# A change to a kernel

A Trainium2 kernel in raw Bass. Each change is traced through the code before it is run; then its result is given, and at the end why.

## The inputs

From the reference program:

~~~python
D_MODEL = 1024
BATCH = 1
SEQ = 256
DEPTH = 2
N_MIXERS = 2
N_POOL_LAYERS = (DEPTH + 1) // 2
N_MLA_LAYERS = DEPTH // 2
POOL_WINDOWS = (2, 4, 8, 16)
N_POOL_GROUPS = len(POOL_WINDOWS)
POOL_GROUP = D_MODEL // N_POOL_GROUPS
N_HEADS = D_MODEL // 128
QK_NOPE_DIM = 128
QK_ROPE_DIM = 64
V_HEAD_DIM = 128
Q_LORA_RANK = 3 * D_MODEL // 8
KV_LORA_RANK = D_MODEL // 8
QK_HEAD_DIM = QK_NOPE_DIM + QK_ROPE_DIM
ROPE_THETA = 10000.0
Q_BLOCK = 128
D_FF = ((8 * D_MODEL // 3 + 255) // 256) * 256
RMS_EPS = 1e-6
DEPTH_2 = 1
MEM_LEN = 256
NSA_HEADS = 8
NSA_KV_HEADS = 2
NSA_HEAD_DIM = 64
NSA_REP = NSA_HEADS // NSA_KV_HEADS
CMP_BLOCK = 32
CMP_STRIDE = 16
SEL_BLOCK = 64
N_SELECT = 16
WINDOW = 512
NSA_WIDTH = NSA_HEADS * NSA_HEAD_DIM
KV_WIDTH = NSA_KV_HEADS * NSA_HEAD_DIM
GMLP_WIDTH = 256
GMLP_GROUPS = 4
GMLP_CHUNK = 128
CONV_WIDTH = 256
CONV_TAPS = 31
MIX_WIDTH = NSA_WIDTH + GMLP_WIDTH + CONV_WIDTH
IN_WIDTH = sum(IN_SPLITS)
XATTN_HEADS = 4
D_FF_2 = 2816
def setup_inputs(seed=0):
    out = dict(first_inputs(seed))
    for name, value in second_inputs(seed + 1).items():
        if name != "x":
            out[name + "_2"] = value
    return out
def setup_inputs(seed=0):
    import zlib
    import numpy as np
    out = dict(_drawn_inputs(seed))
    spreads = {}
    factors = {'norm_mix': 2.823,
     'norm_ffn': 2.699,
     'pool_scale': 2.942,
     'mla_q_norm': 8.0,
     'mla_kv_norm': 8.0,
     'mix_norm_g_2': 3.068,
     'gmlp_ln_g_2': 8.0,
     'gmlp_ln_b_2': 8.0,
     'gmlp_bs_2': 8.0,
     'conv_dw_b_2': 3.306,
     'conv_ln_g_2': 5.937,
     'conv_ln_b_2': 7.751,
     'mix_out_g_2': 3.68,
     'xattn_norm_g_2': 8.0,
     'mem_norm_g_2': 8.0,
     'ffn_norm_g_2': 4.936,
     'ffn_dw_b_2': 5.005,
     'final_norm_g_2': 2.894}
    for name, (base, spread) in spreads.items():
        noise = np.random.default_rng([zlib.crc32(name.encode()), seed]).standard_normal(out[name].shape)
        drawn = base * np.exp(spread * noise) if base else spread * noise
        out[name] = __import__('jax').numpy.asarray(drawn.astype(out[name].dtype))
    for name, factor in factors.items():
        out[name] = (out[name] * factor).astype(out[name].dtype)
    return out
~~~

## The kernel

This version passes the check below. Parts that the changes do not touch are left out, as marked.

~~~python
from contextlib import ExitStack
import numpy as np
import concourse.bass as bass
from concourse import mybir
F32 = mybir.dt.float32
F32R = mybir.dt.float32r
I32 = mybir.dt.int32
ACT = mybir.ActivationFunctionType
ALU = mybir.AluOpType
AX = mybir.AxisListType
P = 128
SEQ = 256
NT = SEQ // P
D = 1024
KD = D // P
# ... lines 16 to 26 left out
ROPE = 64
# ... lines 28 to 35 left out
NSA_HEADS = 8
DH = 64
GROUPS = 2
REP = NSA_HEADS // GROUPS
NSA_SCALE = float(DH) ** -0.5
CMP_BLOCK = 32
CMP_STRIDE = 16
NCMP = (SEQ - CMP_BLOCK) // CMP_STRIDE + 1
CMP_KT = CMP_BLOCK * DH // P
GW = 256
GG = 4
CW_ = 256
TAPS = 31
PAD = TAPS - 1
XHEADS = 4
QUERY_BANK = (5, 1, 0, 1)
XHD = D // XHEADS
XSCALE = float(XHD) ** -0.5
# ... lines 54 to 62 stand in the diff
C_QN, C_KVN = 32, 35
C_MIXN, C_MOUT, C_XN, C_MEMN, C_FN2 = 36, 44, 52, 60, 68
C_CDB = 76
C_CDW = 78
C_PE = C_CDW + 2 * TAPS
# ... lines 68 to 72 left out
K_ID = 0
K_MASK = K_ID + P
# ... lines 75 to 82 stand in the diff
    c[:, K_ID:K_ID + P] = np.eye(P, dtype=np.float32)
    causal = np.where(np.arange(P)[None, :] <= np.arange(P)[:, None], 0.0, NEG).astype(np.float32)
# ... lines 85 to 87 left out
    end = np.arange(NCMP) * CMP_STRIDE + CMP_BLOCK - 1
    ok = (end[None, None, :] <= t[:, :, None]).transpose(1, 0, 2).reshape(P, NT * NCMP)
    c[:, K_CB:K_CB + NT * NCMP] = np.where(ok, 0.0, NEG)
    c[:, K_C01:K_C01 + NT * NCMP] = ok
# ... lines 92 to 99 stand in the diff
        for tok in range(SEQ):
            lo = max(0, tok - win + 1)
# ... lines 102 to 173 left out
def build(nc, w, consts, bands, out):
    blocks = weight_blocks(w)
    names = [b[0] for b in blocks]
    at = {name: names.index(name) for name in names}
# ... lines 178 to 188 left out
    with ExitStack() as ctx:
        def sb(name, shape, dt=F32):
            return ctx.enter_context(nc.sbuf_tensor(name, shape, dt))
        def sem(name):
            return ctx.enter_context(nc.semaphore(name))
# ... lines 194 to 199 left out
        mh = sb("mh", [P, KD, SEQ], F32R)
        ml = sb("ml", [P, KD, SEQ], F32R)
# ... lines 202 to 207 left out
        con = sb("con", [P, NCONST])
# ... lines 209 to 224 left out
        def at_(name, shape, dt=F32, off=None):
            if off is not None:
                cursor[0] = off
            n = 4
            for d in shape[1:]:
                n *= d
            t = nc.alloc_sbuf_tensor_at(name, shape, dt, offset=base + cursor[0])
            cursor[0] += (n + 31) // 32 * 32
            assert cursor[0] <= REGION - 32, (name, cursor[0])
            return t
# ... lines 235 to 257 left out
        XN = 9 * D * 4
# ... lines 259 to 273 left out
        qt = at_("qt", [P, REP, SEQ], off=0)
        kvc = at_("kvc", [P, 2, SEQ])
        vsw = at_("vsw", [P, NT, 2 * P])
        x4 = at_("x4", [P, 2, GROUPS, SEQ])
        fl = at_("fl", [P, 2, CMP_KT, GROUPS, NCMP])
        cw1 = at_("cw1", [P, 2, CMP_KT, DH])
# ... lines 280 to 286 stand in the diff
        gate = at_("gate", [P, NT, 24])
        glf = at_("glf", [24, SEQ])
        acc2 = at_("acc2", [P, HALF])
        yn = at_("yn", [P, NT, D], off=XN)
        e1 = at_("e1", [P, HALF])
# ... lines 292 to 298 stand in the diff
        lst = at_("lst", [P, 64])
        x4_flat = x4[:, :, :, :].rearrange("p a g s -> p (a g s)")
        vg, uu = [x4_flat[:, i * HALF:(i + 1) * HALF].rearrange("p (t c) -> p t c", t=NT) for i in range(2)]
        pct = kvc[:, 0, :]
        ws = acc2[:, :]
        cm = [cw1[:, 0, :, :].rearrange("p k d -> p (k d)")[:, 240 * i:240 * i + 240] for i in range(4)]
# ... lines 305 to 308 left out
        bank = [ctx.enter_context(nc.psum_tensor(f"bank{i}", [P, HALF], F32)) for i in range(8)]
# ... lines 310 to 342 left out
        z_out, ksw_zero = sem("z_out"), sem("ksw_zero")
        z_params = sem("z_params")
        z_ws, ws_loaded, ws_cut = sem("z_ws"), sem("ws_loaded"), sem("ws_cut")
# ... lines 346 to 352 stand in the diff
                                                        sem("vn_done"), sem("mix_mm"), sem("gy_done"))
        ycs_t, cvln_done, cv_a, cy_done = sem("ycs_t"), sem("cvln_done"), sem("cv_a"), sem("cy_done")
        sc_mm, cm_e, pc_done, pc_t, pc_out = (sem("sc_mm"), sem("cm_e"), sem("pc_done"), sem("pc_t"),
                                             sem("pc_out"))
        mask_cut, acc_out, y_nsa = sem("mask_cut"), sem("acc_out"), sem("y_nsa")
        o_cmp, comp_in = sem("o_cmp"), sem("comp_in")
        n_mm, n_max, n_exp, n_t, n_out = sem("n_mm"), sem("n_max"), sem("n_exp"), sem("n_t"), sem("n_out")
        o_all, y_sq, y_rs, y_scaled = sem("o_all"), sem("y_sq"), sem("y_rs"), sem("y_scaled")
# ... lines 361 to 378 left out
        def _(sp):
            def load(n):
                _, _, parts = blocks[n]
                if n >= 3:
                    sp.wait_ge(hi_done, n - 2)
                    sp.wait_ge(lo_done, n - 2)
                for v, (ks, cs_), src in parts:
                    sp.dma_start(v(raw[n % 3])[:, ks, cs_], src).then_inc(raw_full[n % 3], 32 // len(parts))
            def ffn(layer):
# ... lines 388 to 390 left out
                def load_gu(s, j, n):
                    slot = raw[s][:, :].rearrange("p (k h c) -> p k h c", k=KD, h=2)
                    sp.wait_ge(hi_done, n - 2)
# ... lines 394 to 397 left out
                def load_d(s, j, m):
                    if not isinstance(m, int) or m >= 3:
                        sp.wait_ge(d_lo, m - 2)
                    sp.dma_start(draw[s][:, :], dn[bass.ds(j * P, P), :]).then_inc(d_full[s], 16)
                for j in range(3):
                    load_gu((n0 + j) % 3, j, n0 + j)
                sp.wait_ge(region_free, layer + 1)
# ... lines 405 to 413 left out
            for t in range(NT):
                sp.dma_start(xt[:, t, :], x_dram[:, t, :]).then_inc(x_loaded, 16)
# ... lines 416 to 431 left out
            def load_rows(part, signal):
                for i, r, src in part:
                    sp.dma_start(prow[i][r:r + src.shape[0], :], src).then_inc(signal, 16)
            load_rows(rows[:EARLY_ROWS], rows_loaded)
            sp.dma_start(memt[:, :, :], mem_dram).then_inc(mem_loaded, 16)
            load_rows(rows[EARLY_ROWS:], late_rows_loaded)
            n = 1
            while n < NB:
                if names[n].startswith("ffn"):
# ... lines 441 to 446 stand in the diff
                for c in range(2):
                    cs_ = slice(c * HALF, (c + 1) * HALF)
                    sp.wait_ge(scaled, NT + 2 * t + c + 1)
                    sp.dma_start(out_dram[:, t, cs_], xn[:, t, cs_]).then_inc(stored, 16)
            sp.wait_ge(stored, 16 * 2 * NT)
        @block.scalar
        def _(act):
            junk_writer = [None]
            def junk_for(signal, count, width):
                if junk_writer[0] is not None:
                    act.wait_ge(*junk_writer[0])
                junk_writer[0] = (signal, count)
                return junk[:, 0:width]
# ... lines 460 to 470 left out
            def squares(q, src, ready, first):
                for t in range(NT):
                    for c in range(2):
                        if ready is not None:
                            act.wait_ge(ready, first + 2 * t + c)
                        act.activation(junk_for(sq_done, 4 * q + 2 * t + c + 1, HALF),
                                       src[:, t, c * HALF:(c + 1) * HALF], ACT.Square, scale=ROOT_D,
                                       accum_out=ss[:, q, t, c:c + 1]).then_inc(sq_done, 1)
# ... lines 479 to 485 left out
            def mem_block(i):
                n = at[f"mem{i}"]
                act.wait_ge(block_used, n + 1)
                src = bank[7][:, :].rearrange("p (a s) -> p a s", a=2)
                if i < 4:
                    dst = km[:, 2 * i:2 * i + 2, :]
                else:
                    dst = vm[:, :, (i - 4) * 256:(i - 3) * 256]
                act.activation(dst, src, ACT.Copy).then_inc(mem_out, 1)
            def after(name):
                hi(at[name] + 3)
            def ffn(layer, before):
# ... lines 498 to 502 left out
                def step(j, i, jj):
# ... lines 504 to 510 left out
                    if layer == 2:
                        for half, dst in ((0, cg[s]), (1, cu[s])):
                            c2 = C_DW + 2 * NF2 + half * STEPS
                            cb = C_DW + 3 * NF2 + half * STEPS
                            act.activation(dst[:, :], b[:, half * SEQ:(half + 1) * SEQ], ACT.Identity,
                                           scale=col[:, bass.ds(j + c2, 1)],
# ... lines 517 to 551 left out
            act.dma_start(posi[:, :], w["positions"].rearrange("a (t p) -> p (a t)", p=P),
                          allow_slow_non_contiguous=True).then_inc(pos_loaded, 16)
# ... lines 554 to 588 left out
            for t in range(NT):
                act.activation(junk_for(mla_sq, t + 1, QLR), ds[:, t, 0:QLR], ACT.Square,
                               accum_out=mst[:, 0, 0, t:t + 1]).then_inc(mla_sq, 1)
# ... lines 592 to 596 left out
            for t in range(NT):
                act.activation(junk_for(mla_sq, t + 3, KVR), ds[:, t, QLR:QLR + KVR], ACT.Square,
                               accum_out=mst[:, 0, 1, t:t + 1]).then_inc(mla_sq, 1)
            after("down2")
            for f in range(4):
                act.wait_ge(cq_t, f // 2 + 1)
                act.activation(xh[:, f, :], bank[4 + f // 2][:, (f % 2) * SEQ:(f % 2 + 1) * SEQ], ACT.Copy,
                               scale=col[:, C_QN + f:C_QN + f + 1]).then_inc(cq_hi, 1)
# ... lines 605 to 676 left out
            act.activation(wst[:, :, :].rearrange("p g t -> p (g t)"), bank[0][:, :], ACT.Copy).then_inc(ws_out, 1)
            act.wait_ge(block_used, at["z_ksw"] + 1)
            act.wait_ge(ksw_zero, 1)
            for g in range(GROUPS):
                rows_ = slice(g * DH, (g + 1) * DH)
                ins = act.activation(ksw[rows_, g, :, :].rearrange("p a s -> p (a s)"), bank[6][rows_, :], ACT.Copy)
            ins.then_inc(z_out, 1)
            after("z_ksw")
            def nsa_exp(b, g):
                t, br, j0, n = BATCHES[b]
                keys = (t + 1) * P
                act.wait_ge(n_max, b + 1)
                if b >= 1:
                    act.wait_ge(n_t, 2 * (b - 1) + g + 1)
                for j in range(n):
                    h = g * REP + j0 + j
                    act.activation(s2[g][:, j * keys:(j + 1) * keys], bank[g][:, j * keys:(j + 1) * keys], ACT.Exp,
                                   scale=NSA_SCALE, bias=nst[:, 1, t, br, h:h + 1],
                                   accum_out=nst[:, 2, t, br, h:h + 1]).then_inc(n_exp, 1)
            def nsa_pt(b, g):
                act.wait_ge(n_t, 2 * b + g + 1)
                if b >= 1:
                    act.wait_ge(o_all, 2 * (b - 1) + g + 1)
                act.activation(p2[g], bank[6][:, :], ACT.Copy).then_inc(n_out, 1)
            def gelu_square(i):
                act.wait_ge(block_used, at[("z_v", "z_u")[i]] + 1)
                act.wait_ge(*((hc_done, 1) if i == 0 else (gz_d, 3)))
                act.activation(e1[:, :], bank[3][:, :], ACT.Square).then_inc(gz_a, 1)
            def gelu_tanh(i):
                act.wait_ge(gz_d, 3 * i + 2)
                act.activation(e1[:, :], e2[:, :], ACT.Tanh, scale=GELU_S).then_inc(gz_a, 1)
            nsa_exp(0, 0)
            act.wait_ge(block_used, at["z_vsw"] + 1)
            act.activation(vsw[:, :, :].rearrange("p a s -> p (a s)"), bank[7][:, :], ACT.Copy).then_inc(z_out, 1)
            after("z_vsw")
            nsa_exp(0, 1)
            act.wait_ge(block_used, at["z_gl"] + 1)
            act.activation(glf[:, :], bank[3][0:24, 0:SEQ], ACT.Tanh, scale=0.5).then_inc(gl_a, 1)
# ... lines 715 to 724 stand in the diff
            nsa_pt(0, 1)
            nsa_exp(1, 1)
            gelu_square(0)
            nsa_pt(1, 0)
# ... lines 729 to 733 left out
            act.wait_ge(cmp_mm, 1)
            hs = bank[2][0:DH, 0:60]
            act.activation(hg[:, 0, :], hs, ACT.Square).then_inc(cmp_a, 1)
            act.wait_ge(cmp_d, 2)
            act.activation(hg[:, 1, :], hg[:, 2, :], ACT.Tanh, scale=GELU_S).then_inc(cmp_a, 1)
            nsa_pt(2, 0)
            nsa_exp(3, 0)
            gelu_square(1)
            nsa_pt(2, 1)
            gelu_tanh(1)
# ... lines 744 to 792 stand in the diff
            split_t(7, xh, C_XN, 0)
            after(f"wout{WOUT_ORDER[3]}")
            def x_q(h):
                act.wait_ge(block_used, at[f"xq{h}"] + 1)
                act.activation(qx[:, 2 * h:2 * h + 2, :].rearrange("p a s -> p (a s)"), bank[QUERY_BANK[h]][:, :], ACT.Copy) \
# ... lines 798 to 835 left out
        def _(dve):
# ... lines 837 to 977 left out
            def after(name):
                lo(at[name] + 3)
# ... lines 980 to 1078 left out
            for i in range(2, 4):
                if i == 2:
                    dve.wait_ge(v_mm, 3)
                else:
                    dve.wait_ge(block_used, at["ukv"] + 1)
# ... lines 1084 to 1117 left out
            residual(2, block_used, at["wo3"] + 1)
            dve.sem_inc(region_free, 1)
            norm(4, 4, C_FFN + 8)
            after("wo3")
            ffn(1, "mem3")
# ... lines 1123 to 1130 stand in the diff
            split_t(5, xh, xl, C_MIXN, 0)
            after("mem5")
            times_rstd()
            after("z_a")
            dve.wait_ge(z_out, 1)
# ... lines 1136 to 1139 left out
            def conv(first, last):
                for k, c in VECTOR_TAPS[first:last]:
                    tap = col[:, C_CDW + 2 * k + c:C_CDW + 2 * k + c + 1]
                    if k == 0:
                        ins = dve.tensor_scalar(yc[:, 0, :], hc[:, 0, 0:SEQ], tap, col[:, C_CDB:C_CDB + 1],
                                                ALU.mult, ALU.add)
                    else:
                        if (k - 1, c) in VECTOR_TAPS:
                            dve.wait_ge(cv_tap, VECTOR_TAPS.index((k - 1, c)) + 1)
                        else:
                            dve.wait_ge(cv_tap_pool, k)
                        ins = dve.scalar_tensor_tensor(out=yc[:, c, :], in0=hc[:, c, k:k + SEQ], scalar=tap,
                                                       in1=yc[:, c, :], op0=ALU.mult, op1=ALU.add)
                    ins.then_inc(cv_tap, 1)
            def nsa_max(b):
                t, br, j0, n = BATCHES[b]
                dve.wait_ge(n_mm, b + 1)
                for g in range(GROUPS):
                    a = g * REP + j0
                    ins = dve.tensor_reduce(nst[:, 0, t, br, a:a + n], bank[g][:, :].rearrange("p (j s) -> p j s", j=n),
                                            AX.X, ALU.max)
                then(ins)
                top, bias = [nst[:, i, t, br, :].rearrange("p (g j) -> p g j", g=GROUPS)[:, :, j0:j0 + n] for i in (0, 1)]
                dve.tensor_scalar(bias, top, -NSA_SCALE, None, ALU.mult).then_inc(n_max, 1)
            def gelu_in(i):
                dve.wait_ge(gz_a, 2 * i + 1)
                dve.tensor_scalar(e3[:, :], e1[:, :], GELU_C, 1.0, ALU.mult, ALU.add).then_inc(gz_d, 1)
                dve.wait_ge(gz_d, 3 * i + 1)
                dve.tensor_tensor(e2[:, :], e3[:, :], bank[3][:, :], ALU.mult).then_inc(gz_d, 1)
            def gelu_out(i):
                dve.wait_ge(gz_a, 2 * i + 2)
                dve.scalar_tensor_tensor(out=(vg, uu)[i], in0=e1[:, :].rearrange("p (t c) -> p t c", t=NT), scalar=1.0,
                                         in1=bank[3][:, :].rearrange("p (t c) -> p t c", t=NT), op0=ALU.add,
                                         op1=ALU.mult).then_inc(gz_d, 1)
                dve.wait_ge(gz_d, 3 * i + 3)
            gv = gate[:, :, :].rearrange("p t (h b) -> p t b h", b=3)
            def acc_evict(t, br):
                dve.wait_ge(o_all, (2, 4, 8, 12)[2 * t + br])
                r = nst[:, 3, t, br, :]
                then(dve.reciprocal(r, nst[:, 2, t, br, :]))
                then(dve.tensor_tensor(r, r, gv[:, t, 1 + br, :], ALU.mult))
                r = r.rearrange("p (h d) -> p h d", d=1).to_broadcast([P, NSA_HEADS, DH])
                dst = (yn[:, t, 0:HALF], acc2[:, :])[br]
                dve.tensor_tensor(dst.rearrange("p (h d) -> p h d", d=DH),
                                  bank[4 + br][:, :].rearrange("p (h d) -> p h d", d=DH), r, ALU.mult) \
                   .then_inc(acc_out, 1)
                if br == 1:
                    dve.wait_ge(acc_out, 2 * t + 2)
                    return dve.tensor_tensor(yn[:, t, 0:HALF], yn[:, t, 0:HALF], acc2[:, :], ALU.add)
            def comp_add(t):
                dve.wait_ge(o_cmp, t + 1)
# ... lines 1191 to 1197 left out
            conv(12, 18)
            after("z_ksw")
            nsa_max(0)
            conv(18, 24)
# ... lines 1202 to 1212 stand in the diff
                              [list(x4[:, a, :, :].ap[0]), [2, CMP_KT], [SEQ, GROUPS], [CMP_STRIDE, NCMP]])
                pe_ = col[:, C_PE + a * CMP_KT:C_PE + (a + 1) * CMP_KT]
                pe_ = bass.AP(pe_.tensor, pe_.offset, [list(pe_.ap[0]), [1, CMP_KT], [0, GROUPS], [0, NCMP]])
# ... lines 1216 to 1222 stand in the diff
            for t in range(NT):
                dve.bn_stats(lst[:, 6 * t:6 * t + 6], vg[:, t, :])
            then(dve.memset(lst[:, 60:61], 0.0))
            for t in range(NT):
# ... lines 1227 to 1241 stand in the diff
            for t in range(NT):
                then(dve.tensor_scalar(vg[:, t, :], vg[:, t, :], lst[:, 12 + 2 * t:13 + 2 * t], lst[:, 20 + t:21 + t],
                                       ALU.subtract, ALU.mult))
            then(dve.tensor_tensor(vg, vg, lng[:, 0, 0:1, :].to_broadcast([P, NT, GW]), ALU.mult))
            dve.tensor_tensor(vg, vg, lng[:, 0, 1:2, :].to_broadcast([P, NT, GW]), ALU.add).then_inc(vn_done, 1)
            then(acc_evict(0, 1))
# ... lines 1248 to 1255 stand in the diff
                return ap.rearrange("p (t h n) -> p t h n", t=NT, h=NSA_HEADS)
            def m2(ap):
                return ap.rearrange("p (a n) -> p a n", n=NCMP)
            def over_heads(c0):
                return con[:, c0:c0 + NT * NCMP].rearrange("p (t a n) -> p t a n", t=NT, a=1) \
                    .to_broadcast([P, NT, NSA_HEADS, NCMP])
            def per_row(ap):
                return ap.rearrange("p (a b) -> p a b", b=1).to_broadcast([P, NT * NSA_HEADS, NCMP])
            mx = lst[:, 24:24 + 16]
# ... lines 1265 to 1279 stand in the diff
            then(dve.tensor_scalar(mx, mx, TINY, None, ALU.max))
            then(dve.reciprocal(mx, mx))
# ... lines 1282 to 1296 stand in the diff
            for t in range(NT):
                then(dve.tensor_scalar(e3[:, t * GW:(t + 1) * GW], bank[3][:, t * GW:(t + 1) * GW],
                                       lst[:, 40 + 2 * t:41 + 2 * t], lst[:, 44 + t:45 + t], ALU.subtract,
                                       ALU.mult))
            then(dve.tensor_tensor(e3v, e3v, lng[:, 1, 0:1, :].to_broadcast([P, NT, GW]), ALU.mult))
            dve.tensor_tensor(e2v, e3v, lng[:, 1, 1:2, :].to_broadcast([P, NT, GW]), ALU.add) \
               .then_inc(cvln_done, 1)
# ... lines 1304 to 1309 stand in the diff
            dve.sem_inc(y_nsa, 1)
            dve.wait_ge(y_rs, 1)
            for t in range(NT):
# ... lines 1313 to 1319 stand in the diff
            for t in range(NT):
                dve.wait_ge(y_rs, 2 + t)
# ... lines 1322 to 1327 stand in the diff
            normalise(7)
            split_t(7, xh, xl, C_XN, 0)
# ... lines 1330 to 1368 left out
        def _(pool):
# ... lines 1370 to 1409 left out
            inverse_rms(5)
            inverse_rms_after_norm()
# ... lines 1412 to 1418 stand in the diff
                .then_inc(ws_loaded, 16)
            pool.wait_ge(ws_loaded, 16)
            w3 = ws.rearrange("p (g s) -> p g s", g=GG)
            pool.affine_select(out=w3, in_=w3, compare_op=ALU.is_ge, fill=0.0, base=0,
                               pattern=[[0, GG], [-1, P]], channel_multiplier=1).then_inc(ws_cut, 1)
            def conv(k0, k1):
                for k in range(k0, k1):
                    tap = col[:, C_CDW + 2 * k + 1:C_CDW + 2 * k + 2]
                    if k == 0:
                        ins = pool.tensor_scalar(yc[:, 1, :], hc[:, 1, 0:SEQ], tap, col[:, C_CDB + 1:C_CDB + 2],
                                                 ALU.mult, ALU.add)
                    else:
                        pool.wait_ge(cv_tap_pool, k)
                        pool.tensor_scalar(tapped[:, :], hc[:, 1, k:k + SEQ], tap, None, ALU.mult) \
                            .then_inc(tapped_done, 1)
                        pool.wait_ge(tapped_done, k)
                        ins = pool.tensor_tensor(yc[:, 1, :], yc[:, 1, :], tapped[:, :], ALU.add)
                    ins.then_inc(cv_tap_pool, 1)
            def layer_norm_rstd(i, src, dst):
                pool.wait_ge(vn_done, 2 if i == 0 else 5)
# ... lines 1439 to 1447 left out
            pool.wait_ge(y_sq, 4)
            then(pool.tensor_scalar(lst[:, 56:60], lst[:, 34:38], 1.0 / 256, 4.0 * EPS, ALU.mult, ALU.add))
            pool.tensor_tensor(lst[:, 50:54], lst[:, 56:60], mhalf[:, 0:4], ALU.pow).then_inc(y_rs, 1)
            for t in range(NT):
                pool.wait_ge(y_sq, 5 + t)
# ... lines 1453 to 1463 left out
        def _(pe):
# ... lines 1465 to 1516 left out
            def mem_block(i, between=None):
                if i > 0:
                    pe.wait_ge(mem_out, i)
                if i < 4:
                    columns(f"mem{i}", 7, mh, ml, between)
                else:
                    tokens(f"mem{i}", 7, 2 * P, mh, ml)
# ... lines 1524 to 1539 left out
            def ffn(layer, e):
# ... lines 1541 to 1543 left out
                def first_up():
                    pe.wait_ge(lo_done, n0 + 1)
                    for of_lo in (False, True):
                        for k in range(KD):
                            pe.wait_ge(t_lo if of_lo else t_hi, KD * e + k + 1)
                            for half in range(2):
                                o = bank[4 + half][:, of_lo * SEQ:(of_lo + 1) * SEQ]
                                a = (2 * k + half) * P
                                for w_ in ((wh,) if of_lo else (wh, wl)):
                                    ins = pe.matmul(o, w_[n0 % 3][:, a:a + P], (xl if of_lo else xh)[:, k, :],
                                                    start=not of_lo and k == 0 and w_ is wh, stop=True,
                                                    skip_group_check=True)
# ... lines 1556 to 1577 left out
                def down_part(jj, t, c, first, last):
                    s = (m0 + jj) % 3
                    return three(bank[2 * t + c][:, :], hh[s][:, t * P:(t + 1) * P], hl[s][:, t * P:(t + 1) * P],
                                 dh[s][:, c * HALF:(c + 1) * HALF], dl[s][:, c * HALF:(c + 1) * HALF],
                                 first, last, skip_group_check=True)
# ... lines 1583 to 1628 left out
            for k in range(KD):
# ... lines 1630 to 1636 left out
                ins = pe.matmul(b[:, o + P:o + P + EDGE], xt[:, 0, ks], bandr[:, e0:e0 + EDGE], start=False, stop=True,
                                skip_group_check=True)
# ... lines 1639 to 1808 left out
            def tokens_half(name, b, t, a_hi, a_lo):
                h_, l_ = weights(name, KD, 2 * P)
                for k in range(KD):
                    ins = three(bank[b][:, t * 2 * P:(t + 1) * 2 * P], a_hi[:, k, t * P:(t + 1) * P],
                                a_lo[:, k, t * P:(t + 1) * P], h_[:, k, :], l_[:, k, :], k == 0, k == KD - 1)
                if t == 1:
                    ins.then_inc(block_used, 1)
# ... lines 1816 to 1835 left out
            def nsa_pv(b, g):
# ... lines 1837 to 1840 left out
                for j in range(n):
                    h = g * REP + j0 + j
                    for kt in range(t + 1):
                        i = j * (t + 1) + kt
                        c = br * P + g * DH
                        ins = pe.matmul(bank[4 + br][:, h * DH:(h + 1) * DH], p2[g][:, i * P:(i + 1) * P],
                                        vsw[:, kt, c:c + DH], start=(g, j0 + j, kt) == (0, 0, 0), stop=kt == t,
                                        skip_group_check=True)
# ... lines 1849 to 1883 left out
            pe.wait_ge(z_out, 6)
# ... lines 1885 to 1890 left out
            pe.wait_ge(z_ws, 48)
# ... lines 1892 to 1895 left out
            ins.then_inc(cmp_mm, 1)
            nsa_turn(1, 1)
            nsa_pv(1, 0)
            pe.wait_ge(gz_d, 3)
# ... lines 1900 to 1903 left out
            tokens_half("z_u", 3, 1, xh, xl)
# ... lines 1905 to 1950 stand in the diff
            for t in range(NT):
                pe.transpose(bank[2][0:120, t * P:(t + 1) * P], cm[3][:, t * 120:(t + 1) * 120], ident).then_inc(pc_t, 1)
# ... lines 1953 to 1972 stand in the diff
            pe.wait_ge(y_scaled, 6)
            turn(yn, 4, range(4))
# ... lines 1975 to 2062 left out
~~~

## The check

Each version is built for the chip and then run in the instruction-level simulator with its race detector on. The run must end, and the outputs must be finite and agree with the reference within bounds. A version can fail by a data race, a semaphore race, a deadlock, NaN or inf, wrong values, a read of memory that it has not written, or a refusal by the build. The simulator fills memory that was never written with NaN and refuses most reads of bytes that still belong to an earlier tile.

## Change 1, to the kernel above

~~~diff
--- before.py
+++ after.py
@@ -54,9 +54,8 @@
 GELU_C = 0.044715
 GELU_S = float(np.sqrt(2.0 / np.pi))
 WOUT_ORDER = (2, 3, 0, 1)
-POOL_TAPS = 25
-VECTOR_TAPS = ([(k, 0) for k in range(POOL_TAPS)]
-               + [(k, c) for k in range(POOL_TAPS, TAPS) for c in range(2)])
+POOL_TAPS = 18
+VECTOR_TAPS = [(k, 0) for k in range(TAPS)] + [(k, 1) for k in range(POOL_TAPS, TAPS)]
 BATCHES = ((0, 0, 0, 4), (0, 1, 0, 4), (1, 0, 0, 2), (1, 0, 2, 2), (1, 1, 0, 2), (1, 1, 2, 2))
 HEADS_DONE = [sum(GROUPS * x[3] for x in BATCHES[:b]) for b in range(len(BATCHES) + 1)]
 C_MIX0, C_MIX1, C_FFN = 0, 8, 16
@@ -75,8 +74,8 @@
 K_CB = K_MASK + 3 * P
 K_C01 = K_CB + NT * NCMP
 K_INV = K_C01 + NT * NCMP
-K_SEL = K_INV + ROPE // 2
-NCONST = K_SEL + GW
+K_BLK = K_INV + ROPE // 2
+NCONST = K_BLK + NSA_HEADS
 NPOOL = NG * P + NG * EDGE + NG * P
 def constants():
     c = np.zeros((P, NCONST), np.float32)
@@ -92,8 +91,8 @@
     theta = np.float32(10000.0)
     power = np.arange(0, ROPE, 2, dtype=np.float32) / np.float32(ROPE)
     c[:, K_INV:K_INV + ROPE // 2] = (np.float32(1.0) / (theta ** power).astype(np.float32))[None, :]
-    for g in range(GG):
-        c[g, K_SEL + g * GW // GG:K_SEL + (g + 1) * GW // GG] = 1.0
+    for h in range(NSA_HEADS):
+        c[h * NCMP:(h + 1) * NCMP, K_BLK + h] = 0.5
     bands = np.zeros((P, NPOOL), np.float32)
     full = np.zeros((NG, SEQ, SEQ), np.float64)
     for g, win in enumerate(POOL_WINDOWS):
@@ -280,7 +279,7 @@
         cw2 = at_("cw2", [DH, 2, DH])
         hg = at_("hg", [DH, 4, 2 * GROUPS * NCMP])
         kcm = at_("kcm", [P, GROUPS, NCMP])
-        vcs = at_("vcs", [NCMP, GROUPS, DH])
+        hvr = at_("hvr", [DH, NSA_HEADS * NCMP])
         vbd = at_("vbd", [P, NSA_HEADS * DH])
         hc = at_("hc", [P, 2, PAD + SEQ])
         yc = at_("yc", [P, 2, SEQ])
@@ -292,7 +291,7 @@
         e2 = at_("e2", [P, HALF])
         e3 = at_("e3", [P, HALF])
         wst = at_("wst", [P, GG, P])
-        bsr = at_("bsr", [GG, P])
+        bsc = at_("bsc", [P, GG])
         lng = at_("lng", [P, 2, 2, GW])
         p2 = [gain[:, g * HALF:(g + 1) * HALF] for g in range(GROUPS)]
         nst = at_("nst", [P, 4, NT, 2, NSA_HEADS])
@@ -346,7 +345,7 @@
         hc_done, cv_tap, cv_tap_pool = sem("hc_done"), sem("cv_tap"), sem("cv_tap_pool")
         shifted, fl_done, cmp_mm, cmp_a, cmp_d, cmp_out = (sem("shifted"), sem("fl_done"), sem("cmp_mm"),
                                                          sem("cmp_a"), sem("cmp_d"), sem("cmp_out"))
-        vbd_zero, vbd_set = sem("vbd_zero"), sem("vbd_set")
+        kcm_zero, vbd_set = sem("kcm_zero"), sem("vbd_set")
         gl_a, gl_t, gl_done = sem("gl_a"), sem("gl_t"), sem("gl_done")
         gz_a, gz_d = sem("gz_a"), sem("gz_d")
         ws_t, ws_out, ln_rs, vn_done, mix_mm, gy_done = (sem("ws_t"), sem("ws_out"), sem("ln_rs"),
@@ -441,6 +440,12 @@
                     ffn(int(names[n][3:]))
                     n += STEPS
                 else:
+                    if n == at["z_kcvc"] + 6:
+                        sp.wait_ge(z_out, 6)
+                        for g in range(GROUPS):
+                            rows_ = slice(g * DH, (g + 1) * DH)
+                            sp.dma_start(x4[0:DH, :, g, :], kvc[rows_, :, :]).then_inc(shifted, 16)
+                            sp.dma_start(x4[DH:P, :, g, 0:SEQ - 1], kvc[rows_, :, 1:SEQ]).then_inc(shifted, 16)
                     load(n)
                     n += 1
             for t in range(NT):
@@ -715,10 +720,6 @@
             after("z_gl")
             act.wait_ge(block_used, at["z_kcvc"] + 1)
             act.activation(kvc[:, :, :].rearrange("p a s -> p (a s)"), bank[2][:, :], ACT.Copy).then_inc(z_out, 1)
-            act.wait_ge(z_out, 6)
-            for g in range(GROUPS):
-                act.dma_start(x4[0:DH, :, g, :], kvc[g * DH:(g + 1) * DH, :, :]).then_inc(shifted, 16)
-                act.dma_start(x4[DH:P, :, g, 0:SEQ - 1], kvc[g * DH:(g + 1) * DH, :, 1:SEQ]).then_inc(shifted, 16)
             nsa_pt(0, 0)
             nsa_exp(1, 0)
             after("z_kcvc")
@@ -744,49 +745,45 @@
             nsa_exp(3, 1)
             after("z_u")
             act.wait_ge(cmp_mm, 2)
-            act.wait_ge(vbd_zero, 1)
+            act.wait_ge(kcm_zero, 1)
             for g in range(GROUPS):
                 rows_ = slice(g * DH, (g + 1) * DH)
                 ins = act.activation(kcm[rows_, g, :], bank[2][rows_, 64:64 + NCMP], ACT.Copy, scale=0.5)
             ins.then_inc(cmp_out, 1)
-            act.activation(vcs[:, :, :], bank[2][0:NCMP, 128:256].rearrange("n (g d) -> n g d", g=GROUPS), ACT.Copy,
-                           scale=0.5).then_inc(cmp_out, 1)
-            act.wait_ge(cmp_out, 2)
-            for h in range(NSA_HEADS):
-                act.dma_start(vbd[h * NCMP:(h + 1) * NCMP, h * DH:(h + 1) * DH], vcs[:, h // REP, :]) \
-                   .then_inc(vbd_set, 16)
+            def y_squares(s, a, b):
+                for t in range(NT):
+                    act.activation(junk_for(y_sq, 2 * s + t - 1, b - a), yn[:, t, a:b], ACT.Square,
+                                   accum_out=lst[:, 32 + 2 * s + t:33 + 2 * s + t]).then_inc(y_sq, 1)
             nsa_pt(3, 0)
             nsa_exp(4, 0)
+            nsa_pt(3, 1)
+            nsa_exp(4, 1)
             act.wait_ge(cm_e, 1)
             act.activation(cm[1], cm[0], ACT.Exp, scale=NSA_SCALE).then_inc(cm_e, 1)
-            nsa_pt(3, 1)
-            nsa_exp(4, 1)
             nsa_pt(4, 0)
+            nsa_exp(5, 0)
+            act.wait_ge(gy_done, GG)
+            y_squares(1, 512, 768)
             mem_block(6)
-            after("mem6")
-            nsa_exp(5, 0)
             nsa_pt(4, 1)
             nsa_exp(5, 1)
             act.wait_ge(pc_t, NT)
             act.activation(pct[0:120, :], bank[2][0:120, 0:SEQ], ACT.Copy).then_inc(pc_out, 1)
             act.wait_ge(cvln_done, 1)
             act.activation(e1[:, :], e2[:, :], ACT.Tanh, scale=0.5).then_inc(cv_a, 1)
+            after("mem6")
             nsa_pt(5, 0)
-            act.wait_ge(gy_done, 2)
             act.wait_ge(cy_done, 1)
-            for s, (a, b) in ((1, (512, 768)), (2, (768, 1024))):
-                for t in range(NT):
-                    act.activation(junk_for(y_sq, 2 * s + t - 1, b - a), yn[:, t, a:b], ACT.Square,
-                                   accum_out=lst[:, 32 + 2 * s + t:33 + 2 * s + t]).then_inc(y_sq, 1)
-            mem_block(7)
-            after("mem7")
+            y_squares(2, 768, 1024)
             nsa_pt(5, 1)
             split_t(6, xh, C_MOUT, 0, range(4, KD))
+            mem_block(7)
             for t in range(NT):
                 act.wait_ge(y_nsa, t + 1)
                 act.activation(junk_for(y_sq, 5 + t, HALF), yn[:, t, 0:HALF], ACT.Square,
                                accum_out=lst[:, 32 + t:33 + t]).then_inc(y_sq, 1)
             split_t(6, xh, C_MOUT, 4, range(4), 4)
+            after("mem7")
             for i in WOUT_ORDER[:3]:
                 after(f"wout{i}")
             squares(7, xt, res_done, 17)
@@ -1123,8 +1120,7 @@
             residual(3, down_done, 3 + 2 * STEPS)
             dve.wait_ge(gain_loaded, 16)
             times_gain()
-            dve.memset(kcm[:, :, :], 0.0)
-            dve.memset(vbd[:, :], 0.0).then_inc(vbd_zero, 1)
+            dve.memset(kcm[:, :, :], 0.0).then_inc(kcm_zero, 1)
             dve.memset(hc[:, :, 0:PAD], 0.0)
             normalise(6)
             after("mem4")
@@ -1202,11 +1198,12 @@
             after("z_vsw")
             conv(24, 26)
             after("z_gl")
-            nsa_max(1)
             dve.wait_ge(gl_t, 1)
             dve.tensor_scalar(gate[:, :, :], bank[3][:, SEQ:SEQ + NT * 24].rearrange("p (t c) -> p t c", t=NT), 1.0, 0.5,
                               ALU.add, ALU.mult).then_inc(gl_done, 1)
             dve.wait_ge(gl_done, 1)
+            nsa_max(1)
+            conv(26, 30)
             dve.wait_ge(shifted, 64)
             for a in range(2):
                 src = bass.AP(x4[:, a, :, :].tensor, x4[:, a, :, :].offset,
@@ -1216,7 +1213,7 @@
                 dve.tensor_tensor(fl[:, a, :, :, :], src, pe_, ALU.add).then_inc(fl_done, 1)
             dve.wait_ge(fl_done, 2)
             after("z_kcvc")
-            conv(26, 29)
+            conv(30, 31)
             gelu_in(0)
             nsa_max(2)
             gelu_out(0)
@@ -1227,15 +1224,21 @@
                 dve.bn_aggr(lst[:, 12 + 2 * t:14 + 2 * t], lst[:, 6 * t:6 * t + 6]).then_inc(vn_done, 1)
             acc_evict(0, 0)
             after("z_v")
-            conv(29, 33)
+            conv(31, 36)
             dve.wait_ge(cmp_a, 1)
             hs = bank[2][0:DH, 0:60]
             dve.tensor_scalar(hg[:, 3, :], hg[:, 0, :], GELU_C, 1.0, ALU.mult, ALU.add).then_inc(cmp_d, 1)
             dve.wait_ge(cmp_d, 1)
             dve.tensor_tensor(hg[:, 2, :], hg[:, 3, :], hs, ALU.mult).then_inc(cmp_d, 1)
             dve.wait_ge(cmp_a, 2)
-            dve.scalar_tensor_tensor(out=hg[:, 3, :], in0=hg[:, 1, :], scalar=1.0, in1=hs, op0=ALU.add,
-                                     op1=ALU.mult).then_inc(cmp_d, 1)
+            half = GROUPS * NCMP
+            dve.scalar_tensor_tensor(out=hg[:, 3, 0:half], in0=hg[:, 1, 0:half], scalar=1.0, in1=hs[:, 0:half],
+                                     op0=ALU.add, op1=ALU.mult).then_inc(cmp_d, 1)
+            def per_head(ap):
+                return ap.rearrange("p (g a n) -> p g a n", g=GROUPS, a=1).to_broadcast([DH, GROUPS, REP, NCMP])
+            dve.scalar_tensor_tensor(out=hvr[:, :].rearrange("p (g a n) -> p g a n", g=GROUPS, a=REP),
+                                     in0=per_head(hg[:, 1, half:2 * half]), scalar=1.0, in1=per_head(hs[:, half:2 * half]),
+                                     op0=ALU.add, op1=ALU.mult).then_inc(cmp_d, 1)
             nsa_max(3)
             dve.wait_ge(ln_rs, 1)
             dve.wait_ge(z_params, 64)
@@ -1248,8 +1251,22 @@
             gelu_in(1)
             gelu_out(1)
             after("z_u")
-            conv(33, len(VECTOR_TAPS))
+            conv(36, len(VECTOR_TAPS))
+            dve.wait_ge(cmp_mm, 2)
+            dve.tensor_tensor(vbd[0:120, :].rearrange("p (h d) -> p h d", d=DH),
+                              bank[2][0:120, SEQ:SEQ + DH].rearrange("p (h d) -> p h d", h=1)
+                              .to_broadcast([120, NSA_HEADS, DH]),
+                              con[0:120, K_BLK:K_BLK + NSA_HEADS].rearrange("p (h d) -> p h d", d=1)
+                              .to_broadcast([120, NSA_HEADS, DH]), ALU.mult).then_inc(vbd_set, 1)
             nsa_max(4)
+            dve.wait_ge(mix_mm, 1)
+            dve.wait_ge(z_ws, 48)
+            for g in range(GG):
+                c = g * GW // GG
+                dve.scalar_tensor_tensor(out=yn[:, :, 512 + c:512 + c + GW // GG],
+                                         in0=bank[3][:, :].rearrange("p (t c) -> p t c", t=NT)[:, :, c:c + GW // GG],
+                                         scalar=bsc[:, g:g + 1], in1=uu[:, :, c:c + GW // GG], op0=ALU.add,
+                                         op1=ALU.mult).then_inc(gy_done, 1)
             n240 = NT * NSA_HEADS * NCMP
             dve.wait_ge(sc_mm, 1)
             def m3(ap):
@@ -1265,15 +1282,11 @@
             for g in range(GROUPS):
                 bias = con[:, K_CB:K_CB + NT * NCMP].rearrange("p (t a n) -> p t a n", t=NT, a=1) \
                     .to_broadcast([P, NT, REP, NCMP])
-                c = g * n240 // GROUPS
-                sc_g = bank[2][:, c:c + n240 // GROUPS].rearrange("p (t h n) -> p t h n", t=NT, h=REP)
+                sc_g = bank[2][:, 0:n240].rearrange("p (t h g n) -> p t h g n", t=NT, h=REP, g=GROUPS)[:, :, :, g, :]
                 then(dve.tensor_tensor(m3(cm[2])[:, :, g * REP:(g + 1) * REP, :], sc_g, bias, ALU.add))
             then(dve.tensor_reduce(mx, m2(cm[2]), AX.X, ALU.max))
             dve.tensor_tensor(m2(cm[0]), m2(cm[2]), per_row(mx), ALU.subtract).then_inc(cm_e, 1)
-            dve.wait_ge(mix_mm, 1)
-            for t in range(NT):
-                dve.tensor_tensor(yn[:, t, 512:768], bank[3][:, t * GW:(t + 1) * GW], uu[:, t, :],
-                                  ALU.mult).then_inc(gy_done, 1)
+            nsa_max(5)
             dve.wait_ge(cm_e, 2)
             then(dve.tensor_tensor(m3(cm[2]), m3(cm[1]), over_heads(K_C01), ALU.mult))
             then(dve.tensor_reduce(mx, m2(cm[2]), AX.X, ALU.add))
@@ -1282,15 +1295,13 @@
             then(dve.tensor_tensor(mx.rearrange("p (t h) -> p t h", t=NT), mx.rearrange("p (t h) -> p t h", t=NT),
                                    gv[:, :, 0, :], ALU.mult))
             dve.tensor_tensor(m2(cm[3]), m2(cm[2]), per_row(mx), ALU.mult).then_inc(pc_done, 1)
-            nsa_max(5)
-            acc_evict(1, 0)
             dve.wait_ge(ycs_t, 1)
             for t in range(NT):
                 dve.bn_stats(lst[:, 6 * t:6 * t + 6], bank[3][:, t * CW_:(t + 1) * CW_])
             then(dve.memset(lst[:, 60:61], 0.0))
             for t in range(NT):
                 dve.bn_aggr(lst[:, 40 + 2 * t:42 + 2 * t], lst[:, 6 * t:6 * t + 6]).then_inc(vn_done, 1)
-            after("mem6")
+            acc_evict(1, 0)
             dve.wait_ge(ln_rs, 2)
             e3v = e3[:, :].rearrange("p (t c) -> p t c", t=NT)
             e2v = e2[:, :].rearrange("p (t c) -> p t c", t=NT)
@@ -1304,6 +1315,7 @@
             dve.wait_ge(cv_a, 1)
             dve.scalar_tensor_tensor(out=yn[:, :, 768:1024], in0=e1[:, :].rearrange("p (t c) -> p t c", t=NT),
                                      scalar=1.0, in1=e2v, op0=ALU.add, op1=ALU.mult).then_inc(cy_done, 1)
+            after("mem6")
             for t in range(NT):
                 ins = comp_add(t)
                 ins.then_inc(comp_in, 1)
@@ -1313,7 +1325,6 @@
                 for i, a, b in ((1, 512, 768), (2, 768, 1024)):
                     dve.tensor_scalar(yn[:, t, a:b], yn[:, t, a:b], lst[:, 48 + 2 * i + t:49 + 2 * i + t], None,
                                       ALU.mult).then_inc(y_scaled, 1)
-            after("mem7")
             dve.wait_ge(comp_in, NT)
             acc_evict(1, 1).then_inc(y_nsa, 1)
             split_t(6, xh, xl, C_MOUT, 0, range(4, KD))
@@ -1322,6 +1333,7 @@
                 dve.tensor_scalar(yn[:, t, 0:HALF], yn[:, t, 0:HALF], lst[:, 48 + t:49 + t], None, ALU.mult) \
                    .then_inc(y_scaled, 1)
             split_t(6, xh, xl, C_MOUT, 4, range(4), 4)
+            after("mem7")
             for i in WOUT_ORDER[:2]:
                 after(f"wout{i}")
             residual(4, block_used, at[f"wout{WOUT_ORDER[3]}"] + 1)
@@ -1412,7 +1424,7 @@
             pool.wait_ge(down_done, 3 + 2 * STEPS)
             pool.dma_start(cw1[:, :, :, :], w["cmp_w1_2"][0].rearrange("a (k p) d -> p a k d", p=P)).then_inc(z_ws, 16)
             pool.dma_start(cw2[:, :, :], w["cmp_w2_2"][0].rearrange("a p d -> p a d")).then_inc(z_ws, 16)
-            pool.dma_start(bsr[:, :], w["gmlp_bs_2"][0]).then_inc(z_ws, 16)
+            pool.dma_start(bsc[:, :], w["gmlp_bs_2"][0].rearrange("g t -> t g"),allow_slow_non_contiguous=True).then_inc(z_ws, 16)
             for i, name in enumerate(("gmlp_ln_g_2", "gmlp_ln_b_2", "conv_ln_g_2", "conv_ln_b_2")):
                 pool.dma_start(lng[:, i // 2, i % 2, :], w[name][0:1, :].to_broadcast([P, GW])).then_inc(z_params, 16)
             pool.dma_start(ws.rearrange("p (g s) -> p g s", g=GG), w["gmlp_ws_2"][0].rearrange("g t s -> t g s")) \
@@ -1905,46 +1917,42 @@
             nsa_turn(2, 1)
             nsa_pv(2, 0)
             tokens_half("mem6", 7, 0, mh, ml)
-            pe.wait_ge(cmp_d, 3)
+            pe.wait_ge(cmp_d, 4)
             for g in range(GROUPS):
                 pe.matmul(bank[2][g * DH:(g + 1) * DH, 64:64 + NCMP], cw2[:, 0, :], hg[:, 3, g * NCMP:(g + 1) * NCMP],
                           start=True, stop=True)
-            for g in range(GROUPS):
-                ins = pe.matmul(bank[2][0:NCMP, 128 + g * DH:128 + (g + 1) * DH],
-                                hg[:, 3, 30 + g * NCMP:30 + (g + 1) * NCMP], cw2[:, 1, :], start=True, stop=True)
+            ins = pe.matmul(bank[2][0:120, SEQ:SEQ + DH], hvr[:, :], cw2[:, 1, :], start=True, stop=True)
             ins.then_inc(cmp_mm, 1)
             nsa_pv(2, 1)
             nsa_scores(4)
             nsa_turn(3, 0)
-            pe.wait_ge(cmp_out, 2)
-            for g in range(GROUPS):
-                for t, j in ((t, j) for t in range(NT) for j in range(REP)):
-                    c = ((g * NT + t) * REP + j) * NCMP
-                    ins = pe.matmul(bank[2][:, c:c + NCMP], qt[:, j, t * P:(t + 1) * P], kcm[:, g, :], start=True, stop=True)
-            ins.then_inc(sc_mm, 1)
+            pe.wait_ge(vn_done, 3)
+            pe.wait_ge(gz_d, 6)
+            for g in range(GG):
+                c = g * GW // GG
+                ins = pe.matmul(bank[3][:, :].rearrange("p (t c) -> p t c", t=NT)[:, :, c:c + GW // GG], wst[:, g, :],
+                                vg[:, :, c:c + GW // GG], start=True, stop=True, skip_group_check=True)
+            ins.then_inc(mix_mm, 1)
             nsa_turn(3, 1)
             nsa_pv(3, 0)
-            pe.wait_ge(vn_done, 3)
-            pe.wait_ge(gz_d, 6)
-            for t in range(NT):
-                pe.matmul(bank[3][:, t * GW:(t + 1) * GW], bsr[:, :], con[0:GG, K_SEL:K_SEL + GW], start=True, stop=False,
-                          skip_group_check=True)
-                for g in range(GG):
-                    o = t * GW + g * GW // GG
-                    ins = pe.matmul(bank[3][:, o:o + GW // GG], wst[:, g, :], vg[:, t, g * GW // GG:(g + 1) * GW // GG], start=False,
-                                    stop=g == GG - 1, skip_group_check=True)
-            ins.then_inc(mix_mm, 1)
+            pe.wait_ge(cmp_out, 1)
+            pe.wait_ge(vbd_set, 1)
+            for t, j in ((t, j) for t in range(NT) for j in range(REP)):
+                c = (t * REP + j) * GROUPS * NCMP
+                ins = pe.matmul(bank[2][:, c:c + GROUPS * NCMP], qt[:, j, t * P:(t + 1) * P],
+                                kcm[:, :, :].rearrange("p g n -> p (g n)"), start=True, stop=True)
+            ins.then_inc(sc_mm, 1)
             nsa_pv(3, 1)
             nsa_scores(5)
             nsa_turn(4, 0)
-            tokens_half("mem6", 7, 1, mh, ml)
-            pe.wait_ge(gy_done, 2)
+            pe.wait_ge(gy_done, GG)
             pe.wait_ge(cv_tap, len(VECTOR_TAPS))
             for t in range(NT):
                 for c in range(2):
                     ins = pe.transpose(bank[3][:, t * CW_ + c * P:t * CW_ + (c + 1) * P],
                                        yc[:, c, t * P:(t + 1) * P], ident)
             ins.then_inc(ycs_t, 1)
+            tokens_half("mem6", 7, 1, mh, ml)
             nsa_turn(4, 1)
             nsa_pv(4, 0)
             pe.wait_ge(pc_done, 1)
@@ -1953,20 +1961,21 @@
             pe.wait_ge(mem_out, 7)
             tokens_half("mem7", 7, 0, mh, ml)
             nsa_pv(4, 1)
+            def nsa_comp(t):
+                pe.matmul(bank[2 + t][:, :], pct[0:120, t * P:(t + 1) * P], vbd[0:120, :], start=True, stop=True) \
+                  .then_inc(o_cmp, 1)
             nsa_turn(5, 0)
-            tokens_half("mem7", 7, 1, mh, ml)
+            pe.wait_ge(pc_out, 1)
+            nsa_comp(0)
             nsa_turn(5, 1)
             nsa_pv(5, 0)
-            pe.wait_ge(pc_out, 1)
             pe.wait_ge(cvln_done, 1)
-            pe.wait_ge(vbd_set, 16 * NSA_HEADS)
-            for t in range(NT):
-                pe.matmul(bank[2 + t][:, :], pct[0:120, t * P:(t + 1) * P], vbd[0:120, :], start=True, stop=True) \
-                  .then_inc(o_cmp, 1)
+            nsa_comp(1)
             nsa_pv(5, 1)
             pe.wait_ge(comp_in, NT)
             pe.wait_ge(y_scaled, 4)
             turn(yn, 0, range(4, KD))
+            tokens_half("mem7", 7, 1, mh, ml)
             pe.wait_ge(t_lo, KD * 6 + 4)
             row_block("wout2", 2, xh, xl, True, False, (1,), False)
             row_block("wout3", 3, xh, xl, False, False, (1,), False)
~~~

### Trace

1. Inventory, in diff order.
   - Constants: `POOL_TAPS` 25→18, a new `VECTOR_TAPS`, and `K_SEL` replaced by `K_BLK` (8 columns of 0.5).
   - Tiles: `vcs`→`hvr` [64,120], `bsr`→`bsc` [128,4]. `vbd_zero`→`kcm_zero`.
   - SP: takes over the four `x4` shift DMAs before block `z_kcvc+6`.
   - ACT: drops the `vcs` copy and the 8 `vbd` DMAs. `y_squares(1)` moves forward, right after `nsa_exp(5, 0)`. `mem_block(7)` and the `after` calls move.
   - DVE: `vbd` memset gone, conv ranges changed, `hvr` and `vbd` computed, four biased `gy_done` products moved ahead of the softmax, `nsa_max(5)` and `acc_evict(1, 0)` moved.
   - Pool: `bsc` DMA.
   - PE: compressed value matmul to bank 2 columns 256:320, scores with both groups at once, mix matmuls earlier, mem halves moved, `nsa_comp`.

2. Taps. The list has 31 + 13 = 44 entries. Index 31 is (18,1); its predecessor (17,1) is absent, so it waits `cv_tap_pool` 18. The DVE ranges run 24–26, 26–30, 30–31, 31–36, 36–44 with no gap, and PE waits `cv_tap` 44. The Pool's calls to its `conv` are left out, so their bounds cannot be checked.

3. Does the SP wait block itself? Load `z_kcvc+5` needs `hi_done` z_kcvc+3, which `after("z_gl")` supplies before ACT copies `kvc`. SP then waits `z_out` 6, and no load that copy needs is still pending. DVE waits `shifted` 64 = 4×16. The largest `x4` column read is 30 + 14·16 = 254, inside the 255 that the upper rows receive.

4. Compressed values. `hvr` column (g·4+a)·15+n equals h·15+n, and `K_BLK` row h·15+n has 0.5 in column h. The product gives rows 0:120 of `vbd` all 512 columns, so the missing memset leaves nothing unwritten among `vbd[0:120, :]`. The `hvr` instruction has three free dimensions (2,4,15) and a scalar. The Trainium skill notes that the three-3-D-pattern tensor-tensor layout has no immediate; it does not give the layout of `scalar_tensor_tensor`, so a refusal is possible but not established.

5. Scores. Column c = (t·4+j)·30, the last 210, end 240. The view `(t h g n)` with g picked matches it. `kcm` off-diagonal rows are zeroed under `kcm_zero` 1 and PE waits `cmp_out` 1. PE also waits `vbd_set` 1 before overwriting bank 2.

6. ACT's `kcm` copy and DVE's `vbd` product both start on `cmp_mm` 2 and read bank 2 in the same quadrants, with nothing between them. The Trainium skill's PSUM page says that even two reads from different engines in one bank and quadrant collide. Whether the simulator reports read against read is not visible here; it is a second suspicion of the same class.

7. Mix and bias. Bank 3 is written after `gz_d` 6. DVE waits `mix_mm` 1 and `z_ws` 48, and `bsc[p, g]` is the bias of position p in group g. That yields 4 increments of `gy_done`; PE and ACT both wait 4. Operands have two free dimensions. This holds.

8. What else does the earlier `y_squares(1, 512, 768)` touch? It writes `accum_out=lst[:, 32 + 2 * s + t:33 + 2 * s + t]`: for s=1, columns 34 (t=0) and 35 (t=1). The kernel has `mx = lst[:, 24:24 + 16]`, columns 24 to 39. So 34 and 35 lie inside `mx`.

9. When is `mx` live? DVE writes it in the max reduction and reads it for the subtraction that gives `cm_e` 1. Then come `nsa_max(5)`, `dve.wait_ge(cm_e, 2)`, the product into `cm[2]`, `tensor_reduce(mx, ..., ALU.add)`, the `TINY` clamp, `reciprocal`, the gate product, and the read that increments `pc_done`. The second life of `mx` starts after `cm_e` 2.

10. What orders ACT against that? ACT increments `cm_e` to 2, runs `nsa_pt(4, 0)` (waits `n_t` 9, `o_all` 7), then `nsa_exp(5, 0)` (waits `n_max` 6, `n_t` 9), then `act.wait_ge(gy_done, GG)`. On DVE, `n_max` 6 comes from `nsa_max(5)`, before the `cm_e` 2 wait; `gy_done` 4 comes before the whole softmax. PE's `turn(4, 0)` and `pv(3, 0)` precede any wait on `pc_done`. Then does some junk wait help? `junk_for` waits only on the previous writer of `junk`, an ACT activation. None of these signals follows the second use of `mx`.

11. In the old order ACT did both square passes after `cy_done` 1. DVE raised `cy_done` after `pc_done` and the whole conv norm, so `mx` was dead by then. The move removed exactly that wait for s=1; s=2 (columns 36, 37) keeps it.

12. Consequence: ACT's writes of columns 34 and 35 and DVE's reads and writes of 24:40 are unordered. If ACT lands first, the add reduction destroys the sums Pool later reads in `lst[:, 34:38]`; if it lands between, a softmax denominator changes. Both are on SBUF bytes, so the race detector needs no PSUM rule.

13. Remaining order. `mem_block(6)` needs mem6's second half, which PE runs after the `ycs` transposes without needing a later ACT step. `comp 0` waits `pc_out` and `comp 1` waits `cvln_done`. PE's `mem_out` 7 is met by ACT before `nsa_pt(4, 1)`. In the printed lines no cycle is found. `hvr` (480 B) and `bsc` (16 B) are smaller than the tiles replaced.

14. Weighing: the `lst` overlap is unordered on every schedule and is met during the softmax of the compressed branch, ahead of any output comparison. The three-dimension operand could make the build refuse first, and the bank-2 read pair is in the race class as well. The forecast is a data race on `lst` columns 34 and 35.

Verdict before the run: it fails with a data race (chance of passing: 8 in 100).

### Result

The version was refused by the build.

~~~text
AssertionError: scalar_tensor_tensor: in0 lowers to [[240, 64], [15, 2], [0, 4], [1, 15]], which has 3 free dimensions of more than one element; the compiler back end takes at most two besides the partition dimension (contiguous dimensions merge: slice or rearrange the operand so that they do, or issue one scalar_tensor_tensor per outer index) (the compiler back end: "ScalarTensorTensor instruction requires 2D or 3D inputs")
  line 2069, in kernel: build(nc, w, *extra, out)
  line 832, in build: @block.vector
  line 1239, in _: dve.scalar_tensor_tensor(out=hvr[:, :].rearrange("p (g a n) -> p g a n", g=GROUPS, a=REP),
~~~

## Trying a fix

Step 4 suspected this refusal. The message counts in0's free dimensions (2, 4, 15), where `scalar_tensor_tensor` takes two; `in1` repeats the pattern. One instruction per group leaves (4, 15), with one `cmp_d` increment after both. Steps 6 and 12 left two unordered pairs, mended with waits on `cmp_out` and `pc_done`.

~~~diff
--- before.py
+++ after.py
@@ -764,4 +764,5 @@
             nsa_exp(5, 0)
             act.wait_ge(gy_done, GG)
+            act.wait_ge(pc_done, 1)
             y_squares(1, 512, 768)
             mem_block(6)
@@ -1236,8 +1237,12 @@
                                      op0=ALU.add, op1=ALU.mult).then_inc(cmp_d, 1)
             def per_head(ap):
-                return ap.rearrange("p (g a n) -> p g a n", g=GROUPS, a=1).to_broadcast([DH, GROUPS, REP, NCMP])
-            dve.scalar_tensor_tensor(out=hvr[:, :].rearrange("p (g a n) -> p g a n", g=GROUPS, a=REP),
-                                     in0=per_head(hg[:, 1, half:2 * half]), scalar=1.0, in1=per_head(hs[:, half:2 * half]),
-                                     op0=ALU.add, op1=ALU.mult).then_inc(cmp_d, 1)
+                return ap.rearrange("p (a n) -> p a n", a=1).to_broadcast([DH, REP, NCMP])
+            for g in range(GROUPS):
+                v = slice(half + g * NCMP, half + (g + 1) * NCMP)
+                ins = dve.scalar_tensor_tensor(out=hvr[:, g * REP * NCMP:(g + 1) * REP * NCMP]
+                                               .rearrange("p (a n) -> p a n", a=REP),
+                                               in0=per_head(hg[:, 1, v]), scalar=1.0, in1=per_head(hs[:, v]),
+                                               op0=ALU.add, op1=ALU.mult)
+            ins.then_inc(cmp_d, 1)
             nsa_max(3)
             dve.wait_ge(ln_rs, 1)
@@ -1253,5 +1258,5 @@
             after("z_u")
             conv(36, len(VECTOR_TAPS))
-            dve.wait_ge(cmp_mm, 2)
+            dve.wait_ge(cmp_out, 1)
             dve.tensor_tensor(vbd[0:120, :].rearrange("p (h d) -> p h d", d=DH),
                               bank[2][0:120, SEQ:SEQ + DH].rearrange("p (h d) -> p h d", h=1)
~~~

Each `hvr` half fills 60 columns from two-dimensional inputs, and `cmp_d` still ends at 4. `pc_done` follows the last read of `mx`, and DVE reaches it without a later ACT step, so the wait closes the `lst` race without a cycle. `cmp_out` 1 implies `cmp_mm` 2 and precedes ACT's `nsa_pt(3, 0)`. The left-out lines, such as the Pool's tap bounds and what `junk` shares, remain the main risk; a pass is more likely than not. Chance of passing: 70 in 100.

The patched version passed the check.

The run confirms that the build accepts the split and that the patched version passes; it was not run on a chip. No run tested the `cmp_out` and `pc_done` waits alone, so no run shows that either is needed. The second gives up the overlap of `y_squares(1, 512, 768)`, and of ACT's work behind it, with the part of the softmax after `cm_e` 2. Separate columns for `mx` in a wider `lst` would keep that overlap.

## Why change 1 failed

What decides is the dimensions left after contiguous ones merge. In `per_head` the zero step of the repeat stands between the group and the position, so neither neighbour can absorb it; the output is contiguous and could. The limit for this instruction comes from the message alone. Before the change the line worked on plain slices of `hg` and `hs`, and the repeat over heads was made by eight DMAs into `vbd`, so no compute operand carried a zero step there.

On a chip. The build refuses this version, so no program exists and nothing reaches a chip.

The trace in hindsight. Step 4 reached the right instruction and counted "three free dimensions (2,4,15) and a scalar", then left the refusal "possible but not established". It looked to the layout of three 3-D patterns, which does not decide this instruction, and did not test the repeat for merging. The printed code gave a sign, though no proof: the other printed `scalar_tensor_tensor` lines, as in `gelu_out`, the `cy_done` product and the new `gy_done` products, have at most two free dimensions, while the three-dimension add into `fl` is a `tensor_tensor`.

Step 14 ranked wrongly. It noted that the operand "could make the build refuse first", yet forecast the `lst` overlap, although a refusal by the build comes before any schedule.

Steps 8 to 11 recount correctly, and step 6 is sound under the PSUM page. Both are likely second faults, but no run showed either: the patched version mended them together with the refusal.

To carry over. When an operand of a `scalar_tensor_tensor` changes shape, write out its steps and counts and merge what is contiguous: this build takes at most two free dimensions of more than one element, and a zero step between two dimensions that do not merge with it leaves three. Settle a possible refusal before weighing any race, since a refused version never runs.
